# A change to a kernel

A Trainium2 kernel in raw Bass. Each change is traced through the code before it is run; then its result is given, and at the end why.

## The inputs

From the reference program:

~~~python
D_MODEL = 1024
BATCH = 1
SEQ = 1024
DEPTH = 1
GLA_HEADS = 4
GLA_DV = D_MODEL // GLA_HEADS
GLA_DK = GLA_DV // 2
GLA_RANK = 16
GLA_TAU = 16.0
GLA_CHUNK = 64
SWA_HD = 64
SWA_HEADS = D_MODEL // SWA_HD
SWA_KV_HEADS = 2
SWA_WINDOW = 128
ROPE_DIM = SWA_HD // 4
ROPE_THETA = 500000.0
D_FF = 2816
CONV_W = 3
N_BRANCH = 2
LN_EPS = 1e-5
RMS_EPS = 1e-6
ALPHA = (2.0 * DEPTH) ** 0.25
BETA = (8.0 * DEPTH) ** -0.25
N_MOD = 6
SPLITS = (
    GLA_HEADS * GLA_DK,
    GLA_HEADS * GLA_DK,
    GLA_HEADS * GLA_DV,
    GLA_HEADS * GLA_DV,
    GLA_RANK,
    SWA_HEADS * SWA_HD,
    SWA_KV_HEADS * SWA_HD,
    SWA_KV_HEADS * SWA_HD,
    N_BRANCH * D_MODEL,
)
D_IN = sum(SPLITS)
SPLIT_POINTS = tuple(int(v) for v in np.cumsum(SPLITS)[:-1])
_first_inputs = first_inputs
_narrow_inputs = first_inputs
DEPTH_2 = 2
GRID_W = 64
CTX_LEN = 256
N_EVEN = (DEPTH_2 + 1) // 2
N_ODD = DEPTH_2 // 2
NORM_EPS = 1e-6
ROPE_BASE = 10000.0
RET_HEADS = 8
RET_HD = 64
RWKV_HEADS = 8
def setup_inputs(seed=0):
    out = dict(first_inputs(seed))
    for name, value in second_inputs(seed + 1).items():
        if name != "x":
            out[name + "_2"] = value
    return out
def setup_inputs(seed=0):
    import zlib
    import numpy as np
    out = dict(_drawn_inputs(seed))
    spreads = {}
    factors = {}
    for name, (base, spread) in spreads.items():
        noise = np.random.default_rng([zlib.crc32(name.encode()), seed]).standard_normal(out[name].shape)
        drawn = base * np.exp(spread * noise) if base else spread * noise
        out[name] = __import__('jax').numpy.asarray(drawn.astype(out[name].dtype))
    for name, factor in factors.items():
        out[name] = (out[name] * factor).astype(out[name].dtype)
    return out
~~~

## The kernel

This version passes the check below. Parts that the changes do not touch are left out, as marked.

~~~python
import math
from collections import namedtuple
from contextlib import ExitStack, contextmanager
import numpy as np
import concourse.bass as bass
from concourse import mybir
F32 = mybir.dt.float32
I32 = mybir.dt.int32
U32 = mybir.dt.uint32
F32R = mybir.dt.float32r
ALU = mybir.AluOpType
ACT = mybir.ActivationFunctionType
AX_X = mybir.AxisListType.X
P = 128
D = 1024
KC = D // P
SEQ = 1024
NT = SEQ // P
CTX = 256
NTC = CTX // P
ALL = CTX + SEQ
# ... lines 22 to 25 left out
DMA = 16
# ... lines 27 to 30 left out
        def sb(label, shape, dt=F32):
            return mem.enter_context(nc.sbuf_tensor(f"{name}_{label}", shape, dt))
        def ps(label, shape=(P, 512), dt=F32):
# ... lines 34 to 124 left out
        acc = [ps(f"acc{i}") for i in range(nb)]
# ... lines 126 to 224 left out
def gemm_units(s, sb, ps, hi, lo, w, strips, plan):
# ... lines 226 to 230 left out
    acc = [ps(f"g_acc{i}") for i in range(2)]
# ... lines 232 to 235 left out
    first = [min(u for u in range(units) if plan[u].strip == st) for st in range(len(strips))] + [units]
    def ahead(u):
# ... lines 238 to 296 left out
def norm_stage(nc, name, ident, src, row0, ntiles, hT, tok0, norm=None, scale=None, shift=None, weight=None,
               res=None, gate=None, alpha=1.0, affine=None, keep=None, final=None, res_row0=0):
    eps2 = 1e-5 if norm == "ln" else 1e-6
    with stage(nc, name, "rows_in", "x_even", "x_odd", "r_even", "r_odd", "gated", "x_free", "chain", "xn", "turned", "ps_free", "var", "std", "kept_even", "kept_odd", "cols") as (block, s, sb, ps):
# ... lines 301 to 311 left out
        acc = [ps(f"acc{i}") for i in range(4)]
# ... lines 313 to 317 left out
        def _(act):
# ... lines 319 to 330 left out
            with act.Fori(0, ntiles // 2) as i:
                for par in range(2):
# ... lines 333 to 335 left out
                    if norm and final is None:
                        act.wait_ge(s.turned, 2 * i + par + 1)
                        for k in range(KC):
                            bank = 2 * par + k // 4
                            op = act.activation(hT[:, k, bass.ds(i * (2 * P) + (tok0 + par * P), P)],
                                                acc[bank][:, (k % 4) * P:(k % 4 + 1) * P], ACT.Identity,
                                                scale=cols[:, 0, k:k + 1], bias=cols[:, 1, k:k + 1])
# ... lines 343 to 451 left out
GH, GDK, GDV, CH = 4, 128, 256, 64
# ... lines 453 to 455 left out
def project_stage(nc, name, ident, parts, w, tiles, kinds, hi=None, lo=None, gates=None, alpha=1.0, affine=None, norm="rms", final=None):
# ... lines 457 to 462 left out
    with stage(nc, name, "const", "cols", "w_even", "w_odd", "w_hi", "w_lo", "x_even", "x_odd", "silu", "gated", "turned", "y_hi", "y_lo", "mm", "r_out", "r_free",
# ... lines 464 to 484 left out
        acc = [[ps(f"acc{i}{j}") for j in range(2)] for i in range(2)]
# ... lines 486 to 590 left out
        def _(act):
# ... lines 592 to 608 left out
            def step(what, t):
# ... lines 610 to 629 left out
                if what == "back" and hi is not None:
# ... lines 631 to 636 left out
                    for k in range(KC):
                        act.activation(h[:, k, :], pb[k // 4][:, (k % 4) * P:(k % 4 + 1) * P], ACT.Identity,
                                       scale=cols[:, m, 0, k:k + 1], bias=cols[:, m, 1, k:k + 1])
# ... lines 640 to 646 left out
        def _(dve):
# ... lines 648 to 684 left out
            def step(what, t):
# ... lines 686 to 695 left out
                if what == "norm":
# ... lines 697 to 709 left out
                    if t:
                        if hi is not None:
                            dve.wait_ge(s.back, t)
# ... lines 713 to 719 left out
                if what == "back" and hi is not None:
                    dve.wait_ge(s.h_hi, t + 1)
                    dve.tensor_tensor(lo[:, :, rows(tiles[t].row)], h[:], hi[:, :, rows(tiles[t].row)], ALU.subtract).then_inc(s.h_lo, 1)
# ... lines 723 to 732 left out
def gla_stage(nc, ident, P1, w_lr, b_lr, norm_g, t_prefix, t_suffix, t_causal, YB, Y1):
    with stage(nc, "gla", "const", "init", "x_even", "x_odd", "lrT", "lrT_c", "z", "abs", "ln1", "g", "turned", "gsum", "dmid",
# ... lines 735 to 870 left out
        def _(act):
# ... lines 872 to 881 left out
            def body(t, par, more):
# ... lines 883 to 887 left out
                act.activation(e_dn[:], dmid[:], ACT.Exp, scale=-1.0).then_inc(s.e_mid, 1)
# ... lines 889 to 916 left out
        def _(dve):
# ... lines 918 to 924 left out
            def decay(t):
                dve.wait_ge(s.ln1, t + 1)
                dve.scalar_tensor_tensor(g[:], pz[:], 0.0, za[:], ALU.min, ALU.subtract).then_inc(s.g, 1)
            def body(t, par, more=True):
# ... lines 929 to 934 left out
                dve.tensor_tensor(dmid[:], cum, mid[:].broadcast_to([P, 2 * GH, CH]), ALU.subtract).then_inc(s.dmid, 1)
                dve.wait_ge(s.turned, t + 1)
                scale = float(GDK) ** -0.5
# ... lines 938 to 986 left out
NEG = -1.0e30
ROPE_F = 8
# ... lines 989 to 994 left out
def swa_tables():
# ... lines 996 to 999 left out
    first = np.concatenate([np.full((P, P), NEG), cur], 1).astype(np.float32)
    freq = (500000.0 ** (-(np.arange(0, 16, 2, dtype=np.float32) / 16))).astype(np.float32)
    return mask, first, np.tile(freq, NT)[None, :]
# ... lines 1003 to 1026 left out
def in_stage(nc, ident, src, shift_scale, w_in, P1, pos, sinks, t_mask, t_first, t_freq, YB, conds, mods):
    with stage(nc, "g_in", "cond", "silu", "rows_in", "cols_T", "cols", "in_even", "in_odd", "var", "std", "xn", "in_T", "h", "h_hi", "h_lo",
# ... lines 1029 to 1039 left out
        ang = sb("ang", [P, NT, ROPE_F])
        turns = sb("turns", [P, NT, ROPE_F])
        arg = sb("arg", [P, 2, NT, 1, ROPE_F])
# ... lines 1043 to 1240 left out
        def _(act):
# ... lines 1242 to 1284 left out
            def unit(u):
# ... lines 1286 to 1288 left out
                if u == SWA_FROM - 2:
                    act.wait_ge(s.arg, 1)
                    act.activation(cs[:], arg[:], ACT.Sin).then_inc(s.table, 1)
                gemm.split_hi(act, gemm.ahead(u))
                gemm.evacuate_act(act, u)
            def first(t):
# ... lines 1295 to 1300 left out
        def _(dve):
# ... lines 1302 to 1318 left out
            def turn_in(t):
# ... lines 1320 to 1327 left out
                dve.tensor_tensor(lo[:, :, rows(t * P)], h, hi[:, :, rows(t * P)], ALU.subtract).then_inc(s.h_lo, 1)
# ... lines 1329 to 1355 left out
            def angles():
# ... lines 1357 to 1363 left out
                dve.sem_inc(s.arg, 1)
# ... lines 1365 to 1433 left out
            def first(t):
# ... lines 1435 to 1441 left out
def ffn_up_stage(nc, ident, hi, lo, w_up, conv_w, conv_b, fT):
    with stage(nc, "up", "taps_in", "taps_T", "taps", "w_in", "hi_done", "lo_done", "mm", "act_c", "conv", "gelu", "ps_free") as (block, s, sb, ps):
# ... lines 1444 to 1449 left out
        acc = [[ps(f"acc{i}{j}", [P, SEQ]) for j in range(2)] for i in range(2)]
# ... lines 1451 to 1489 left out
        def _(act):
# ... lines 1491 to 1496 left out
            def convolve(j, par):
                for side in range(2):
# ... lines 1499 to 1501 left out
                    act.activation(cv[:, side], acc[par][side][:], ACT.Identity, scale=taps[:, 2, col], bias=taps[:, 3, col]).then_inc(s.act_c, 1)
# ... lines 1503 to 1507 left out
        def _(dve):
# ... lines 1509 to 1514 left out
            def split_lo(j, par):
                dve.wait_ge(s.hi_done, j + 1)
                dve.tensor_tensor(w_lo[:, par], w_buf[:], w_hi[:, par], ALU.subtract).then_inc(s.lo_done, 1)
# ... lines 1518 to 1531 left out
U_RQ, U_RV, U_RZ, U_WZ, U_SHIFT, SHIFT_W, EVEN_IN = 0, 1024, 1536, 2048, 2560, 1792, 4352
HN, HD = 8, 64
BWD_ORDER = [1, 0] + list(range(NTA - 1, NTC - 1, -1))
def retention_tables():
# ... lines 1536 to 1538 left out
    ang = np.concatenate([(t // 64).astype(np.float32)[:, None] * inv, (t % 64).astype(np.float32)[:, None] * inv], -1).astype(np.float32)
# ... lines 1540 to 1548 left out
def retention_stage(nc, ident, U2, decay, t_rope, t_dist, t_qpos, t_kpos, YB2):
    with stage(nc, "ret", "const", "init", "dec", "exps", "dmat", "in0", "in1", "in2", "in3", "in4", "ropes_even", "ropes_odd", "rope_free", "k_dec", "kv",
# ... lines 1551 to 1585 left out
        def ahead(eng, front, back):
# ... lines 1587 to 1600 left out
        def _(sp):
# ... lines 1602 to 1614 left out
            def load_z(i, par):
                sp.dma_start(z[:, par], U2[rows(i * (2 * P) + par * P), U_RZ:U_WZ]).then_inc((s.z_even, s.z_odd)[par], DMA)
# ... lines 1617 to 1652 left out
        def _(pe):
# ... lines 1654 to 1680 left out
            def output(t, par):
# ... lines 1682 to 1686 left out
                for b in range(4):
                    pair = po[:, 2 * b:2 * b + 2, :].rearrange("p h d -> p (h d)")
# ... lines 1689 to 1697 left out
        def _(act):
# ... lines 1699 to 1701 left out
            act.wait_ge(s.dec, 1)
# ... lines 1703 to 1729 left out
        def _(dve):
# ... lines 1731 to 1739 left out
            dve.sem_inc(s.dec, 1)
# ... lines 1741 to 1820 left out
            ahead(dve, decays, norm_gate)
def shift_tables():
    at = np.arange(P)
    shift = 0.5 * (np.abs(at[:, None] - at[None, :]) == 1) - np.eye(P)
    ends = np.zeros((2, 3, P), np.float32)
# ... lines 1826 to 1834 stand in the diff
    def share(slot, slots, pieces):
        return range(slot * pieces // slots, (slot + 1) * pieces // slots) if 0 <= slot < slots else ()
# ... lines 1837 to 1849 stand in the diff
            yield "slot", SLOTS * t
            yield "okk", t
            yield "lora_end", t
            yield "lora_out", t
            if more:
                yield "shift", t + 1
            yield "slot", SLOTS * t + 1
            yield "bonus", t
            if more:
                yield "shift_out", t + 1
                yield "mix", t + 1
            yield "slot", SLOTS * t + 2
            if more:
                yield "low", t + 1
                yield "lora", t + 1
            yield "dirs", t
            yield "slot", SLOTS * t + 3
            yield "dots", t
        yield "spec_out", UNITS - 1
    def in_order(part):
        for what, n in order():
# ... lines 1871 to 1890 stand in the diff
        ends2 = sb("ends2", [2, 3, P])
        diff = sb("diff", [P, SHIFT_W])
        mu_r = sb("mu_r", [P, SHIFT_W])
        rowsb = {n: sb(n, [P, 512]) for n in ("kkr", "kar", "rkr")}
        b_rows = sb("b_rows", [P, 2, 2, 512])
# ... lines 1896 to 1899 left out
        td = sb("td", [P, 2, P])
        tT = sb("tT", [P, 2, P])
        sg = sb("sg", [P, 2, 2, 512])
        okk = sb("okk", [P, 2, 512])
        od = sb("od", [P, 2, 2, 3, 512])
# ... lines 1905 to 1924 stand in the diff
            def load_x(t):
                par = t % 2
                if t >= 2:
                    sp.wait_ge(s.k_done, t - 1)
                    sp.wait_ge((s.rv_even, s.rv_odd)[par], t // 2 * (2 * DMA))
                sp.dma_start(x[:, par], U2p[t * P + 1:(t + 1) * P + 1, U_SHIFT:EVEN_IN]).then_inc((s.x_even, s.x_odd)[par], DMA)
            def load_outside(t):
                if t:
                    sp.wait_ge(s.ring, 8 * (t - 1) + 4)
                for n, row in enumerate((t * P, (t + 1) * P + 1)):
                    sp.dma_start(outside[n:n + 1], U2p[row:row + 1, U_SHIFT:EVEN_IN]).then_inc(s.outside, DMA)
            def store_rv(t):
                par, tile = t % 2, slice(t * P, (t + 1) * P)
                sp.wait_ge(s.mixed, t + 1)
                sp.dma_start(PC[tile, 0:512], x[:, par, 0:512]).then_inc((s.rv_even, s.rv_odd)[par], DMA)
# ... lines 1940 to 1955 stand in the diff
                if what == "front":
                    load_x(0)
                    load_outside(0)
                    sp.dma_start(shift[:], t_shift).then_inc(s.front, DMA)
                    sp.dma_start(ends2[:], t_ends2).then_inc(s.front, DMA)
                    sp.dma_start(mu_r[:], mu.partition_broadcast(P)).then_inc(s.front, DMA)
                    load_x(1)
                    for dst, src in ((rowsb["kkr"], kk_w), (rowsb["kar"], ka), (rowsb["rkr"], rk)):
                        sp.dma_start(dst[:], src.partition_broadcast(P)).then_inc(s.const, DMA)
                    sp.dma_start(lw[:, 0], w2.rearrange("d r n -> (d r) n")).then_inc(s.const, DMA)
                    sp.dma_start(lw[:, 1], a2.rearrange("d r n -> (d r) n")).then_inc(s.const, DMA)
                    load_dec(0)
                    for d in range(2):
                        sp.dma_start(b_rows[:, 0, d], w0[d].partition_broadcast(P)).then_inc(s.const, DMA)
                        sp.dma_start(b_rows[:, 1, d], a0[d].partition_broadcast(P)).then_inc(s.const, DMA)
                    load_dec(1)
                if what == "mix":
                    if t + 1 < NTA:
                        load_outside(t + 1)
# ... lines 1975 to 1984 stand in the diff
                if what == "spec_out" and t % 4 == 3 and t // 4 + 2 < FCH:
                    load_w(t // 4 + 2)
            in_order(part)
            sp.wait_ge(s.rv_even, NTA // 2 * 2 * DMA)
            sp.wait_ge(s.rv_odd, NTA // 2 * 2 * DMA)
        @block.gpsimd
        def _(pool):
# ... lines 1992 to 1998 stand in the diff
                    pool.wait_ge(s.k_done, t + 1)
                    tile, done = slice(t * P, (t + 1) * P), (s.stored_even, s.stored_odd)[par]
# ... lines 2001 to 2010 stand in the diff
                    pool.dma_start(KS[o, fr * P:(fr + 1) * P, n * 2 * HYW:(n + 1) * 2 * HYW], so[:, par].rearrange("p a c -> p (a c)")).then_inc((s.ks_even, s.ks_odd)[par], DMA)
            in_order(part)
# ... lines 2013 to 2020 stand in the diff
                if what == "sine":
                    wt, src = ((w1s, feats[0:33]), (w2s, hid))[t]
                    if t == 0:
                        pe.wait_ge(s.f_const, 4 * DMA)
                    else:
                        pe.wait_ge(s.sine, 1)
                    for hf in range(2):
# ... lines 2028 to 2050 stand in the diff
                    for n in range(2):
                        op = pe.transpose(pt[:, n, :], td[:, n, :], ident[:])
                    op.then_inc(s.turned, 1)
                if what == "shift":
                    if t == 0:
                        pe.wait_ge(s.front, 3 * DMA)
                    pe.wait_ge((s.x_even, s.x_odd)[t % 2], (t // 2 + 1) * DMA)
                    pe.wait_ge(s.outside, (t + 1) * (2 * DMA))
                    kind = 1 if t == NTC - 1 else 2 if t == NTC else 0
                    for n, (c, e) in enumerate(PARTS):
                        use = 8 * t + n
                        if use >= 3:
                            pe.wait_ge(s.freed, use - 2)
                        bank = ring[use % 3][:, 0:e - c]
                        pe.matmul(bank, shift[:], x[:, t % 2, c:e], start=True, stop=False)
                        pe.matmul(bank, ends2[:, kind], outside[:, c:e], start=False, stop=True).then_inc(s.ring, 1)
                if what in ("lora", "lora_end"):
                    if t == 0:
                        pe.wait_ge(s.const, 9 * DMA)
                    pe.wait_ge(s.tT, t + 1)
                    for n, d in ((0, 0), (0, 1), (1, 0)) if what == "lora" else ((1, 1),):
                        use, half = 8 * t + 4 + 2 * n + d, slice(d * 64, (d + 1) * 64)
                        pe.wait_ge(s.freed, use - 2)
                        pe.matmul(ring[use % 3][:], tT[half, n, :], lw[half, n, :], start=True, stop=True).then_inc(s.ring, 1)
            in_order(part)
        @block.scalar
        def _(act):
            for n, v in enumerate((b1, f1, b2, f2)):
                act.dma_start(cols[:, n:n + 1], v.rearrange("(p a) -> p a", a=1), allow_slow_non_contiguous=True).then_inc(s.f_cols, DMA)
            def part(what, t):
                par = t % 2
                if what == "sine":
                    act.wait_ge(s.arg, t + 1)
                    act.activation(hid, arg, ACT.Sin).then_inc(s.sine, 1)
                if what == "low":
                    act.wait_ge(s.mixed, t + 1)
                    if t:
                        act.wait_ge(s.turned, t)
                    act.activation(td[:, 0, :], x[:, par, 1536:1664], ACT.Tanh)
                    act.activation(td[:, 1, :], x[:, par, 1664:1792], ACT.Copy)
                    act.drain()
                    act.sem_inc(s.tanh, 1)
                    if t:
                        act.wait_ge(s.ring, 8 * t)
                    act.wait_ge(s.turned, t + 1)
                    act.activation(tT[:], pt[:], ACT.Copy).then_inc(s.tT, 1)
                if what == "norm":
                    act.wait_ge(s.norm_sq, t + 1)
                    act.activation(ss[:], ss[:], ACT.Sqrt).then_inc(s.root, 1)
                if what == "lora_out":
                    act.wait_ge(s.lora_b, t + 1)
                    act.activation(sg[:], sg[:], ACT.Sigmoid).then_inc(s.sig, 1)
                if what == "spec_out":
                    act.wait_ge(s.s_mm, t + 1)
                    if t >= 2:
                        act.wait_ge(s.s_out, t - 1)
                    act.activation(odd[:, par], acc[:, 2 * par + 1], ACT.Copy).then_inc(s.odd_out, 1)
            in_order(part)
        @block.vector
        def _(dve):
            kf = kk[:].rearrange("p h d -> p (h d)")
# ... lines 2112 to 2122 stand in the diff
                    halves = lambda v: v.rearrange("p (a c) -> p a c", a=2)
                    dve.tensor_scalar(halves(ang), acc[0:64, 0:2], cols[:, 2 * t:2 * t + 1], cols[:, 2 * t + 1:2 * t + 2], ALU.add, ALU.mult)
                    dve.drain()
                    reduced_sine(dve, arg, ang, turns, 0.0)
                    dve.sem_inc(s.arg, 1)
                if what == "shift_out":
                    if t == 0:
                        dve.wait_ge(s.front, 3 * DMA)
                    for n, (c, e) in enumerate(PARTS):
                        use = 8 * t + n
                        dve.wait_ge(s.ring, use + 1)
                        dve.tensor_tensor(diff[:, c:e], ring[use % 3][:, 0:e - c], mu_r[:, c:e], ALU.mult).then_inc(s.freed, 1)
# ... lines 2135 to 2155 left out
                if what == "lora_out":
                    for n in range(2):
                        for d in range(2):
                            use = 8 * t + 4 + 2 * n + d
                            dve.wait_ge(s.ring, use + 1)
                            dve.tensor_tensor(sg[:, n, d], ring[use % 3][:], b_rows[:, n, d], ALU.add).then_inc(s.freed, 1)
# ... lines 2162 to 2165 left out
                if what == "dirs":
# ... lines 2167 to 2171 left out
                    for d in range(2):
                        dve.scalar_tensor_tensor(sg[:, 1, d], sg[:, 1, d], 1.0, rowsb["kar"][:], ALU.subtract, ALU.mult)
# ... lines 2174 to 2176 left out
                    dve.drain()
                if what == "dots":
                    dve.tensor_tensor(kf, od[:, par, 0, 1], od[:, par, 1, 1], ALU.add)
                    dve.drain()
                    dve.tensor_tensor(kk[:], kk[:], sq[:], ALU.mult)
# ... lines 2182 to 2207 stand in the diff
                        dve.wait_ge((s.ks_even, s.ks_odd)[par], t // 2 * DMA)
                    dve.tensor_tensor(so[:, par, 0], acc[:, 2 * par], odd[:, par], ALU.add)
                    dve.tensor_tensor(so[:, par, 1], acc[:, 2 * par], odd[:, par], ALU.subtract)
                    dve.drain()
                    dve.sem_inc(s.s_out, 1)
            in_order(part)
# ... lines 2214 to 2225 left out
        before = (j < t) if d == 0 else (j > t)
# ... lines 2227 to 2241 left out
def rwkv_stage(nc, ident, PC, PD, t_sums, t_ends, t_pairs, t_level, t_eye16, AD, TD, RW):
# ... lines 2243 to 2263 left out
    def tokens(i, d):
# ... lines 2265 to 2269 left out
    with stage(nc, "rwkv", "const", "init", "in_f", "in_b", "v_f", "v_b", "gsum", "exps", "late", "ew", "turned0", "turned1", "turned_out", "cleared", "amat", "a_out", "mc",
# ... lines 2271 to 2294 left out
        T = sb("T", [P, HN, HD])
# ... lines 2296 to 2313 left out
        def _(sp):
# ... lines 2315 to 2319 left out
            def part(what, n, i, d):
                if what == "load_in":
                    tile = tokens(i, d)
                    wait(sp, s.gsum, (n - 1) * 3)
                    wait(sp, s.ew, n)
                    wait(sp, s.late, n - 1)
                    done = (s.in_f, s.in_b)[d]
                    sp.dma_start(xd[:, d].rearrange("p a n -> p (a n)"), PD[d, tile, :]).then_inc(done, DMA)
                    sp.dma_start(xr[:], PC[tile, 0:512]).then_inc(done, DMA)
                    sp.dma_start(xk[:], PC[tile, 1024:1536]).then_inc(done, DMA)
                    if n == 0:
                        sp.wait_ge(s.init, 1)
                        for k in range(2):
                            for c in range(2):
                                for g, rs in enumerate(halves):
                                    sp.dma_start(half(TD[c][k], g), T0[rs, k]).then_inc(s.zeroed, DMA)
                        sp.wait_ge(s.zeroed, 8 * DMA)
                if what == "load_v":
                    wait(sp, s.m_mm, n - 3)
                    wait(sp, s.o_mm, n - 3)
                    sp.dma_start(v[:, n % 4], PC[tokens(i, d), 512:1024]).then_inc((s.v_f, s.v_b)[d], DMA)
                if what == "tri_out":
                    sp.wait_ge(s.a_out, n * HN + HN)
                    wait(sp, (s.dg_f, s.dg_b)[d], i * DMA)
                    for g, rs in enumerate(halves):
                        sp.dma_start(half(AD[d], g), A[rs, n % 4, :, 0, rs]).then_inc((s.a_st_f, s.a_st_b)[d], DMA)
                if what == "tri_in":
                    sp.wait_ge((s.a_st_f, s.a_st_b)[d], (i + 1) * (2 * DMA))
                    wait(sp, s.solved, n - 1)
                    wait(sp, s.flipped, n - 1)
                    sp.dma_start(dg[:, d], blocks(AD[d])).then_inc((s.dg_f, s.dg_b)[d], DMA)
                if what == "inv_out":
                    wait(sp, (s.t_in_f, s.t_in_b)[d], i * (4 * DMA))
                    sp.wait_ge(s.solved, n + 1)
                    sp.dma_start(blocks(TD[d][0]), inv[:, d, 0]).then_inc((s.t_st_f, s.t_st_b)[d], DMA)
                    sp.wait_ge(s.flipped, n + 1)
                    sp.dma_start(blocks(TD[d][1]), inv[:, d, 1]).then_inc((s.t_st_f, s.t_st_b)[d], DMA)
                if what == "inv_in":
                    sp.wait_ge((s.t_st_f, s.t_st_b)[d], (i + 1) * (2 * DMA))
                    if n >= 2:
                        sp.wait_ge(s.tt_out, (n - 2) * (NL - 1) + 1)
                    for k, dst in enumerate((T0, TT0)):
                        for g, rs in enumerate(halves):
                            sp.dma_start(dst[rs, d], half(TD[d][k], g)).then_inc((s.t_in_f, s.t_in_b)[d], DMA)
            in_order(part)
        @block.gpsimd
        def _(pool):
# ... lines 2367 to 2370 left out
            def part(what, n, i, d):
                if what == "late_keys":
                    pool.wait_ge((s.in_f, s.in_b)[d], (i + 1) * (3 * DMA))
                    pool.wait_ge(s.exps, 2 * n + 2)
                    wait(pool, s.m_mm, n - 3)
                    pool.tensor_tensor(lat[:, n % 4, 0], xd[:, d, 2], ex[:, 3], ALU.mult)
                    pool.tensor_tensor(lat[:, n % 4, 1], xd[:, d, 1], ex[:, 3], ALU.mult)
                    pool.drain()
                    pool.sem_inc(s.late, 1)
                if what == "out_out":
                    pool.wait_ge(s.o_out, n + 1)
                    pool.dma_start(RW[d, tokens(i, d), :], O[:, d]).then_inc((s.stored_f, s.stored_b)[d], DMA)
# ... lines 2383 to 2386 left out
        def _(pe):
            pe.wait_ge(s.const, 5 * DMA)
            def part(what, n, i, d):
# ... lines 2390 to 2402 left out
                if what in ("turn0", "turn1"):
                    first, turned = (0, s.turned0) if what == "turn0" else (2, s.turned1)
# ... lines 2405 to 2490 left out
        def _(act):
            act.wait_ge(s.init, 1)
            def part(what, n, i, d):
# ... lines 2494 to 2558 left out
        def _(dve):
# ... lines 2560 to 2577 left out
            def part(what, n, i, d):
# ... lines 2579 to 2635 left out
def rwkv_out_stage(nc, RW, PC, U2, ln_w, ln_b, YB2):
    with stage(nc, "rwo", "const", "x_even", "x_odd", "bonus", "y_done", "center", "sq", "var", "std", "silu", "stored_even", "stored_odd") as (block, s, sb, ps):
# ... lines 2638 to 2649 left out
        def _(sp):
            sp.dma_start(w_r[:], ln_w.partition_broadcast(P)).then_inc(s.const, DMA)
            sp.dma_start(b_r[:], ln_b.partition_broadcast(P)).then_inc(s.const, DMA)
            def load(i, par):
# ... lines 2654 to 2659 left out
                sp.dma_start(v[:, par].rearrange("p h d -> p (h d)"), PC[t, 512:1024]).then_inc(done, DMA)
                sp.dma_start(dot[:, par, :, 0], PC[t, 1536:1536 + HN]).then_inc(done, DMA)
# ... lines 2662 to 2703 left out
        def _(dve):
            dve.wait_ge(s.const, 2 * DMA)
            with dve.Fori(0, NTA // 2) as i:
                for par in range(2):
# ... lines 2708 to 2717 left out
                    dve.tensor_tensor(h0, h0, mean[:].broadcast_to([P, HN, HD]), ALU.subtract).then_inc(s.center, 1)
# ... lines 2719 to 2736 left out
HYW = 512
NFREQ = SEQ
HALF = NFREQ // 2
FCH = HALF // P
GRID_C, GRID_R = 64, 16
WIN_R, WIN_C = 8, 16
def hyena_tables():
# ... lines 2744 to 2746 left out
    ang = (np.float32(2.0 * math.pi / SEQ) * np.arange(SEQ, dtype=np.float32)[:, None] * bands[None]).astype(np.float32)
    feats = np.concatenate([t, np.cos(ang), -np.sin(ang)], -1).astype(np.float32).T.copy()
# ... lines 2749 to 2751 left out
    both = np.stack([np.cos(th), np.sin(th)], 1).astype(np.float32)
    both = both.reshape(NT // 2, P, 2, 2, FCH, P)
# ... lines 2754 to 2757 left out
    before, behind = np.ones((P, NT), np.float32), np.ones((P, NT), np.float32)
    before[0, 0] = 0.0
# ... lines 2760 to 2913 left out
def conv_stage(nc, name, t_fwd, t_inv, zin, KS, gate, bias, ZO):
    with stage(nc, name, "z_in", "b_in", "f_even", "f_odd", "k_even", "k_odd", "fwd_mm", "odd_out", "read", "prod", "mixed", "i_even", "i_odd",
# ... lines 2916 to 2920 left out
        odd = sb("odd", [P, 2, HYW])
        zz = sb("zz", [P, 2, 2, HYW])
# ... lines 2923 to 2927 left out
        acc = [[[ps(f"acc{i}{n}{r}") for r in range(2)] for n in range(2)] for i in range(2)]
        yac = acc[0][0]
        @block.sync
        def _(sp):
# ... lines 2932 to 2934 left out
            for f in range(FCH):
                if f >= 2:
                    sp.wait_ge(s.fwd_mm, (f - 1) * 2)
                sp.dma_start(w[:, f % 2], t_fwd[f]).then_inc((s.f_even, s.f_odd)[f % 2], DMA)
                if f >= 2:
                    sp.wait_ge(s.prod, f - 1)
                sp.dma_start(ks[:, f % 2].rearrange("p n a c -> p (n a c)"), KS[f * P:(f + 1) * P, :]).then_inc((s.k_even, s.k_odd)[f % 2], DMA)
# ... lines 2942 to 2990 left out
        def _(act):
            for f in range(FCH):
                for n in range(2):
# ... lines 2994 to 2996 left out
                    act.activation(odd[:, n], acc[f % 2][n][1][:], ACT.Copy).then_inc(s.odd_out, 1)
        @block.vector
        def _(dve):
            for f in range(FCH):
                par = f % 2
                for n in range(2):
                    dve.wait_ge(s.odd_out, 2 * f + n + 1)
# ... lines 3004 to 3015 left out
                first, second = prod[:, par, 0], prod[:, par, 1]
# ... lines 3017 to 3044 left out
def na_stage(nc, ident, U3, KV3, BIAS, NA):
# ... lines 3046 to 3051 left out
    with stage(nc, "na", "init", "k_in", "q_in", "v_in", "b_in", "turned", "qk_out", "q_bd", "s_mm", "s_done", "neg_max", "probs",
# ... lines 3053 to 3090 left out
        def _(sp):
# ... lines 3092 to 3100 left out
            sp.dma_start(vl[:, NT:2 * NT - 1], U3[GRID_C:SEQ - GRID_C, O_NV:O_NZ].rearrange("(t p) c -> p t c", p=P)).then_inc(s.v_in, DMA)
# ... lines 3102 to 3109 left out
        def _(pe):
# ... lines 3111 to 3124 left out
            def step(u, par, at):
                if active(at, 0):
# ... lines 3127 to 3132 left out
                    pe.matmul(pS[par][:, WK:NK], qbd[:, par], kT[:, bass.ds(col, CTX)], start=True, stop=True).then_inc(s.s_mm, 1)
# ... lines 3134 to 3180 left out
        def _(dve):
# ... lines 3182 to 3194 left out
            def step(u, par, at):
                if active(at, 0):
                    _, _, off = place(u)
                    if at is None or u + 1 < NU:
                        if at != 0:
                            dve.wait_ge(s.s_mm, u)
                        spread(u + 1, 1 - par)
                    dve.wait_ge(s.s_mm, u + 1)
# ... lines 3203 to 3225 left out
def tables():
    prefix, suffix, causal = gla_tables()
    mask, first, freq = swa_tables()
    rope, dist, q_pos, k_pos = retention_tables()
    shift, ends2 = shift_tables()
    sums, ends, pairs, level, eye16 = rwkv_tables()
    feats, decay, fwd, inv = hyena_tables()
# ... lines 3233 to 3258 left out
def program(nc, T):
    def scratch(name, *shape):
        return nc.dram_tensor(name, shape, F32, kind="Internal").ap()
# ... lines 3262 to 3265 left out
    U2p = scratch("U2p", ALL + 2, EVEN_IN)
    U2 = U2p[1:ALL + 1, :]
    YB2 = scratch("YB2", ALL, D)
    PC, PD = scratch("PC", ALL, 3 * 512 + HN), scratch("PD", 2, ALL, 3 * 512)
    RW = scratch("RW", 2, ALL, 512)
    AD = [scratch(f"AD{d}", HN * NB * (BASE * HD + BASE)) for d in range(2)]
    TD = [[scratch(f"TD{d}{k}", HN * NB * (BASE * HD + BASE)) for k in range(2)] for d in range(2)]
    H1 = scratch("H1", SEQ, D)
    U3p = scratch("U3p", SEQ + 2, ODD_IN)
# ... lines 3275 to 3281 stand in the diff
    part1 = lambda n: mod1[0, n * D:(n + 1) * D]
    part2 = lambda layer, who, n: mod2[layer, who, n * D:(n + 1) * D]
    with nc.sbuf_tensor("ident", [P, P], F32) as ident:
        start_stage(nc, ident, T["t_eye"], (U2p, U3p))
        ada_stage(nc, [([T["c"][0]], T["w_ada"][0][:, 0:2 * D], T["b_ada"][0][0:2 * D], mod1[:, 0:2 * D])])
        rest = [((0,), T["w_ada"][0][:, c:c + MOD_W], T["b_ada"][0][c:c + MOD_W], mod1[:, c:c + MOD_W]) for c in range(2 * D, 6 * D, MOD_W)]
        rest += [((1, 2), T["ada_w_2"][n][:, c:c + MOD_W], T["ada_b_2"][n][c:c + MOD_W], mod2[n][:, c:c + MOD_W]) for n in range(2) for c in range(0, 3 * D, MOD_W)]
        in_stage(nc, ident, x, mod1[0, 0:2 * D], T["w_in"][0], P1, T["positions"][0], T["swa_sinks"][0], T["t_mask"], T["t_first"], T["t_freq"], YB,
# ... lines 3290 to 3292 left out
        with ExitStack() as behind:
# ... lines 3294 to 3298 left out
            gemm_stage(nc, "g_down", fT, None, FC, NT, T["w_down"][0], D1, width=256)
        with split_pair(nc, "h3", ALL) as (hi, lo):
          with nc.sbuf_tensor("h3T", [P, KC, ALL], F32) as hT:
            norm_stage(nc, "n3", ident, X1, 0, NT, hT, CTX, norm="rms", scale=part2(0, 0, 1), shift=part2(0, 0, 0), weight=T["norm_w_2"][0],
                       res=D1, gate=part1(5), alpha=ALPHA, affine=(T["ln2_g"][0], T["ln2_b"][0]), keep=X2)
            norm_stage(nc, "n3c", ident, ctx, 0, NTC, hT, 0, norm="rms", scale=part2(0, 1, 1), shift=part2(0, 1, 0), weight=T["norm_w_2"][0])
            split_stage(nc, "h3s", hT, hi, lo, KC)
          gemm_stage(nc, "g_even", hi, lo, KC, NTA, T["even_w_in_2"][0], U2, width=384)
# ... lines 3307 to 3313 stand in the diff
          project_stage(nc, "proj2", ident, [YB2], T["even_w_out_2"][0],
                        [Tile(t * P, tile(ctx, t), 1, None) for t in range(NTC)] + [Tile(CTX + t * P, tile(X2, t), 0, tile(H1, t)) for t in range(NT)],
                        [Kind(part2(0, who, 2), part2(1, who, 1), part2(1, who, 0), T["norm_w_2"][1]) for who in range(2)], hi, lo)
          odd_stage(nc, ident, hi, lo, T["odd_w_in_2"][0], U3, U3p, KV3, T["hy_conv_w_2"][0], T["hy_conv_b_2"][0], T["t_edges_seq"], VX,
                    T["na_rpb_2"][0], T["t_hot"], BIAS)
        for order, (zin, zout) in enumerate(((VX[:, 0:HYW], Z1), (Z1, Z2))):
            conv_stage(nc, f"conv{order}", T["t_fwd"], T["t_inv"], zin, KS[order], VX[:, (order + 1) * HYW:(order + 2) * HYW], T["hy_bias_2"][0, order], zout)
# ... lines 3321 to 3323 left out
def kernel(**inputs):
# ... lines 3325 to 3327 left out
    arrays, T = {}, {}
    for name, a in list(inputs.items()) + list(tables().items()):
        a = np.ascontiguousarray(a)
        arrays[f"in_{name}"] = a
        T[name] = nc.dram_tensor(f"in_{name}", a.shape, mybir.dt.from_np(a.dtype), kind="ExternalInput").ap()
    T["out"] = nc.dram_tensor("out_y", (1, SEQ, D), F32, kind="ExternalOutput").ap()
# ... lines 3334 to 3336 left out
~~~

## The check

Each version is built for the chip and then run in the instruction-level simulator with its race detector on. The run must end, and the outputs must be finite and agree with the reference within bounds. A version can fail by a data race, a semaphore race, a deadlock, NaN or inf, wrong values, a read of memory that it has not written, or a refusal by the build. The simulator fills memory that was never written with NaN and refuses most reads of bytes that still belong to an earlier tile.

## Change 1, to the kernel above

~~~diff
--- before.py
+++ after.py
@@ -1826,9 +1826,9 @@
     ends[0, 0:2, 0] = 0.5
     ends[1, (0, 2), P - 1] = 0.5
     return shift.astype(np.float32), ends
-def rwkv_prep_stage(nc, ident, U2p, mu, w0, w2, a0, a2, kk_w, ka, rk, t_shift, t_ends2, PC, PD, t_feats, t_decay, w1, b1, f1, w2h, b2, f2, w3, FS, t_fwd, KS):
+def rwkv_prep_stage(nc, ident, U2p, mu, w0, w2, a0, a2, kk_w, ka, rk, t_shift, t_ends2, PC, PD, t_feats, t_decay, w1, b1, f1, w2h, b2, f2, w3, t_fwd, KS):
     SLOTS = 4
-    FILTER_SLOTS, SPEC_FROM = 3 * SLOTS, 4 * SLOTS + 1
+    FILTER_SLOTS, SPEC_FROM = 6, 7
     UNITS = 2 * FCH * 2
     SPEC_SLOTS = NTA * SLOTS - SPEC_FROM
     PARTS = ((0, 512), (512, 1024), (1024, 1536), (1536, SHIFT_W))
@@ -1837,13 +1837,14 @@
     def order():
         yield "front", 0
         yield "sine", 0
-        yield "sine", 1
-        yield "filter", 0
         yield "shift", 0
         yield "shift_out", 0
         yield "mix", 0
+        yield "sine", 1
         yield "low", 0
         yield "lora", 0
+        yield "pair", 0
+        yield "filter", 0
         for t in range(NTA):
             more = t + 1 < NTA
             yield "norm", t
@@ -1871,20 +1872,18 @@
             if what != "slot":
                 part(what, n)
                 continue
-            for k in share(n, FILTER_SLOTS, 2 * NT):
-                part("sum" if k % 2 else "scale", k // 2)
-                if k % 2 == 0 and k // 2 + 1 < NT:
-                    part("filter", k // 2 + 1)
-            if n == FILTER_SLOTS:
-                part("load_z", 0)
+            for k in share(n, FILTER_SLOTS, NT):
+                part("scale", k)
+                if k + 1 < NT:
+                    part("filter", k + 1)
             for k in share(n - SPEC_FROM, SPEC_SLOTS, UNITS):
                 if k:
                     part("spec_out", k - 1)
                 part("spec", k)
     with stage(nc, "prep", "front", "const", "x_even", "x_odd", "outside", "mixed", "norm_sq", "root", "tanh", "turned", "tT",
                "ring", "freed", "lora_b", "sig", "k_done", "rv_even", "rv_odd", "stored_even", "stored_odd",
-               "f_const", "f_cols", "h_mm", "arg", "sine", "dec_even", "dec_odd", "w3_mm", "scaled", "f_done", "fs0", "fs1",
-               "z0_in", "z1_in", "w_even", "w_odd", "s_mm", "odd_out", "s_out", "ks_even", "ks_odd") as (block, s, sb, ps):
+               "f_const", "f_cols", "h_mm", "arg", "sine", "dec_even", "dec_odd", "paired", "first", "w3_mm", "scaled",
+               "w_even", "w_odd", "s_mm", "odd_out", "s_out", "ks_even", "ks_odd") as (block, s, sb, ps):
         x = sb("x", [P, 2, SHIFT_W])
         outside = sb("outside", [2, SHIFT_W])
         shift = sb("shift", [P, P])
@@ -1905,20 +1904,18 @@
         dots = sb("dots", [P, 2, HN])
         pt = ps("pt", [P, 2, P])
         ring = [ps(f"ring{n}") for n in range(3)]
-        z = sb("z", [P, 2, 8 * SEQ])
-        feats, ang, turns, arg, hid = (z[0:64, 0, n * SEQ:(n + 1) * SEQ] for n in range(5))
-        w3s = z[0:64, 0, 5 * SEQ:7 * SEQ]
-        dec = z[:, 0, 7 * SEQ:8 * SEQ].rearrange("p (b c) -> p b c", b=2)
-        zz = z[:].rearrange("p o (r t a c) -> p o r t a c", r=2, t=NT // 2, a=2)
+        z = sb("z", [P, 2, 2, NT // 2, 2, HYW])
+        ws = sb("ws", [P, 6 * SEQ])
+        feats, ang, turns, arg, hid = (ws[0:64, n * SEQ:(n + 1) * SEQ] for n in range(5))
+        w3p = ws[0:64, SEQ:3 * SEQ]
+        dec = ws[:, 5 * SEQ:6 * SEQ].rearrange("p (b c) -> p b c", b=2)
+        w = ws[:, 0:4 * SEQ].rearrange("p (b k n q) -> p b k n q", b=2, k=NT, n=2)
+        so = ws[:, 4 * SEQ:6 * SEQ].rearrange("p (b a c) -> p b a c", b=2, a=2)
+        w3s = sb("w3s", [64, 2 * SEQ])
         w1s = sb("w1s", [33, 64])
         w2s = sb("w2s", [64, 64])
         cols = sb("cols", [64, 4])
-        first = sb("first", [P, 1])
-        f = sb("f", [P, 4, HYW])
-        fo = sb("fo", [P, 4, HYW])
-        w = sb("w", [P, 2, NT, 2, P])
         odd = sb("odd", [P, 2, HYW])
-        so = sb("so", [P, 2, 2, HYW])
         acc = ps("acc", [P, 4, HYW])
         @block.sync
         def _(sp):
@@ -1940,16 +1937,12 @@
                 sp.dma_start(PC[tile, 512:1024], x[:, par, 1024:1536]).then_inc((s.rv_even, s.rv_odd)[par], DMA)
             def load_dec(k):
                 if k >= 2:
-                    sp.wait_ge(s.scaled, k - 1)
-                sp.dma_start(dec[:, k % 2], t_decay[k * P:(k + 1) * P, :]).then_inc((s.dec_even, s.dec_odd)[k % 2], DMA)
-            def load_z(o):
-                sp.wait_ge((s.fs0, s.fs1)[o], NT * DMA)
-                if o == 0:
-                    sp.wait_ge(s.scaled, NT)
-                for r in range(2):
-                    sp.dma_start(zz[:, o, r], FS[o].rearrange("(t p r) (a c) -> r p t a c", p=P, r=2, a=2)[r]).then_inc((s.z0_in, s.z1_in)[o], DMA)
+                    sp.wait_ge(s.scaled, 4 * (k - 1))
+                sp.dma_start(dec[:, k % 2], t_decay.rearrange("(t p r) c -> t r p c", p=P, r=2)[k // 2, k % 2]).then_inc((s.dec_even, s.dec_odd)[k % 2], DMA)
             def load_w(c):
-                if c >= 2:
+                if c < 2:
+                    sp.wait_ge(s.scaled, 4 * NT)
+                else:
                     sp.wait_ge(s.s_mm, 4 * (c - 1))
                 sp.dma_start(w[:, c % 2], t_fwd[c]).then_inc((s.w_even, s.w_odd)[c % 2], DMA)
             def part(what, t):
@@ -1975,10 +1968,8 @@
                     store_rv(t)
                 if what == "scale" and t + 2 < NT:
                     load_dec(t + 2)
-                if what == "load_z":
+                if what == "scale" and t == NT - 1:
                     load_w(0)
-                    load_z(0)
-                    load_z(1)
                     load_w(1)
                 if what == "dots" and t + 2 < NTA:
                     load_x(t + 2)
@@ -1992,7 +1983,7 @@
             pool.dma_start(feats[0:33], t_feats).then_inc(s.f_const, DMA)
             pool.dma_start(w1s[:], w1).then_inc(s.f_const, DMA)
             pool.dma_start(w2s[:], w2h).then_inc(s.f_const, DMA)
-            pool.dma_start(w3s, w3).then_inc(s.f_const, DMA)
+            pool.dma_start(w3s[:], w3).then_inc(s.f_const, DMA)
             def part(what, t):
                 par = t % 2
                 if what == "dots":
@@ -2001,10 +1992,6 @@
                     pool.dma_start(PC[tile, 1024:1536], okk[:, par]).then_inc(done, DMA)
                     pool.dma_start(PC[tile, 1536:], dots[:, par]).then_inc(done, DMA)
                     pool.dma_start(PD[:, tile, :].rearrange("d p n -> p d n"), od[:, par].rearrange("p d a n -> p d (a n)")).then_inc(done, DMA)
-                if what == "sum":
-                    pool.wait_ge(s.f_done, t + 1)
-                    for n in range(2):
-                        pool.dma_start(FS[n, t * P:(t + 1) * P, :], fo[:, 2 * n:2 * n + 2].rearrange("p a c -> p (a c)")).then_inc((s.fs0, s.fs1)[n], DMA)
                 if what == "spec_out":
                     pool.wait_ge(s.s_out, t + 1)
                     fr, o, n = t // 4, t // 2 % 2, t % 2
@@ -2013,8 +2000,6 @@
             for par in range(2):
                 pool.wait_ge((s.stored_even, s.stored_odd)[par], NTA // 2 * (3 * DMA))
                 pool.wait_ge((s.ks_even, s.ks_odd)[par], UNITS // 2 * DMA)
-            pool.wait_ge(s.fs0, NT * DMA)
-            pool.wait_ge(s.fs1, NT * DMA)
         @block.tensor
         def _(pe):
             def part(what, t):
@@ -2028,23 +2013,23 @@
                         op = pe.matmul(acc[0:64, hf], wt[:], src[:, hf * HYW:(hf + 1) * HYW], start=True, stop=True)
                     op.then_inc(s.h_mm, 1)
                 if what == "filter":
-                    pe.wait_ge(s.sine, 2)
-                    if t:
-                        pe.wait_ge(s.scaled, t)
+                    pe.wait_ge(s.paired, 1)
+                    tokens = hid.rearrange("p (t q r) -> p t r q", q=P, r=2)[:, t // 2, t % 2]
                     for n in range(4):
-                        op = pe.matmul(acc[:, n], hid[:, t * P:(t + 1) * P], w3s[:, n * HYW:(n + 1) * HYW], start=True, stop=True)
-                    op.then_inc(s.w3_mm, 1)
+                        if t:
+                            pe.wait_ge(s.scaled, 4 * (t - 1) + n + 1)
+                        pe.matmul(acc[:, n], tokens, w3p[:, n * HYW:(n + 1) * HYW], start=True, stop=True).then_inc(s.w3_mm, 1)
                 if what == "spec":
                     c, o, n = t // 4, t // 2 % 2, t % 2
-                    pe.wait_ge((s.z0_in, s.z1_in)[o], 2 * DMA)
                     pe.wait_ge((s.w_even, s.w_odd)[c % 2], (c // 2 + 1) * DMA)
                     if t >= 2:
                         pe.wait_ge(s.s_out, t - 1)
                     else:
-                        pe.wait_ge(s.scaled, NT)
+                        pe.wait_ge(s.scaled, 4 * NT)
+                        pe.wait_ge(s.first, 1)
                     for r in range(2):
                         for k in range(NT // 2):
-                            op = pe.matmul(acc[:, 2 * n + r], w[:, c % 2, r * (NT // 2) + k, n, :], zz[:, o, r, k, n, :], start=k == 0, stop=k == NT // 2 - 1)
+                            op = pe.matmul(acc[:, 2 * n + r], w[:, c % 2, r * (NT // 2) + k, n, :], z[:, o, r, k, n, :], start=k == 0, stop=k == NT // 2 - 1)
                     op.then_inc(s.s_mm, 1)
                 if what == "low":
                     pe.wait_ge(s.tanh, t + 1)
@@ -2112,11 +2097,6 @@
             def part(what, t):
                 par = t % 2
                 r, k = x[:, par, 0:512], x[:, par, 512:1024]
-                if what == "front":
-                    dve.memset(first[:], 1.0)
-                    dve.drain()
-                    dve.memset(first[0:1, :], 0.0)
-                    dve.drain()
                 if what == "sine":
                     dve.wait_ge(s.f_cols, 4 * DMA)
                     dve.wait_ge(s.h_mm, t + 1)
@@ -2182,26 +2162,30 @@
                     dve.drain()
                     dve.tensor_reduce(dots[:, par], kk[:], AX_X, ALU.add).then_inc(s.k_done, 1)
                     dve.drain()
+                if what == "pair":
+                    dve.wait_ge(s.f_const, 4 * DMA)
+                    dve.wait_ge(s.sine, 2)
+                    for o in range(2):
+                        ahead, back = (w3s[:, (2 * o + n) * HYW:(2 * o + n + 1) * HYW] for n in range(2))
+                        dve.tensor_tensor(w3p[:, 2 * o * HYW:(2 * o + 1) * HYW], ahead, back, ALU.add)
+                        dve.tensor_tensor(w3p[:, (2 * o + 1) * HYW:(2 * o + 2) * HYW], ahead, back, ALU.subtract)
+                    dve.drain()
+                    dve.sem_inc(s.paired, 1)
                 if what == "scale":
                     dve.wait_ge((s.dec_even, s.dec_odd)[par], (t // 2 + 1) * DMA)
-                    dve.wait_ge(s.w3_mm, t + 1)
                     for n in range(4):
-                        dve.tensor_tensor(f[:, n], acc[:, n], dec[:, par], ALU.mult)
-                    dve.drain()
-                    dve.sem_inc(s.scaled, 1)
+                        dve.wait_ge(s.w3_mm, 4 * t + n + 1)
+                        dve.tensor_tensor(z[:, n // 2, t % 2, t // 2, n % 2], acc[:, n], dec[:, par], ALU.mult).then_inc(s.scaled, 1)
                     if t == 0:
-                        for n in (1, 3):
-                            dve.tensor_scalar(f[:, n], f[:, n], first[:, 0:1], None, ALU.mult)
                         dve.drain()
-                if what == "sum":
-                    if t:
-                        dve.wait_ge(s.fs0, t * DMA)
-                        dve.wait_ge(s.fs1, t * DMA)
-                    for n in range(2):
-                        dve.tensor_tensor(fo[:, 2 * n], f[:, 2 * n], f[:, 2 * n + 1], ALU.add)
-                        dve.tensor_tensor(fo[:, 2 * n + 1], f[:, 2 * n], f[:, 2 * n + 1], ALU.subtract)
-                    dve.drain()
-                    dve.sem_inc(s.f_done, 1)
+                        for o in range(2):
+                            both = z[0:1, o, 0, 0]
+                            dve.tensor_tensor(odd[0:1, o], both[:, 0], both[:, 1], ALU.add)
+                            dve.drain()
+                            for n in range(2):
+                                dve.tensor_scalar(both[:, n], odd[0:1, o], 0.5, None, ALU.mult)
+                        dve.drain()
+                        dve.sem_inc(s.first, 1)
                 if what == "spec_out":
                     dve.wait_ge(s.odd_out, t + 1)
                     if t >= 2:
@@ -3275,7 +3259,7 @@
     U3 = U3p[1:SEQ + 1, :]
     KV3 = scratch("KV3", CTX, 1024)
     VX = scratch("VX", SEQ, 3 * HYW)
-    FS, KS = scratch("FS", 2, SEQ, 2 * HYW), scratch("KS", 2, HALF, 4 * HYW)
+    KS = scratch("KS", 2, HALF, 4 * HYW)
     Z1, Z2, NA = (scratch(n, SEQ, HYW) for n in ("Z1", "Z2", "NA"))
     BIAS = scratch("BIAS", HN * (2 * WIN_R - 1), GRID_C * GRID_C)
     x, ctx = T["x"][0], T["ctx_2"][0]
@@ -3307,7 +3291,7 @@
         retention_stage(nc, ident, U2, T["ret_decay_2"][0], T["t_rope"], T["t_dist"], T["t_qpos"], T["t_kpos"], YB2)
         rwkv_prep_stage(nc, ident, U2p, T["rw_mu_2"][0], T["rw_w0_2"][0], T["rw_w2_2"][0], T["rw_a0_2"][0], T["rw_a2_2"][0], T["rw_kk_2"][0],
                         T["rw_ka_2"][0], T["rw_rk_2"][0].rearrange("h d -> (h d)"), T["t_shift"], T["t_ends2"], PC, PD, T["t_feats"], T["t_decay"], T["hy_w1_2"][0], T["hy_b1_2"][0], T["hy_f1_2"][0], T["hy_w2_2"][0],
-                        T["hy_b2_2"][0], T["hy_f2_2"][0], T["hy_w3_2"][0], FS, T["t_fwd"], KS)
+                        T["hy_b2_2"][0], T["hy_f2_2"][0], T["hy_w3_2"][0], T["t_fwd"], KS)
         rwkv_stage(nc, ident, PC, PD, T["t_sums"], T["t_ends"], T["t_pairs"], T["t_level"], T["t_eye16"], AD, TD, RW)
         rwkv_out_stage(nc, RW, PC, U2, T["rw_ln_w_2"][0], T["rw_ln_b_2"][0], YB2)
         with split_pair(nc, "h4", ALL) as (hi, lo):
~~~

### Trace

1. Diff inventory.
- Signature, call and `program`: `FS` goes; `KS` and `t_fwd` stay.
- `FILTER_SLOTS, SPEC_FROM = 6, 7`, formerly 12 and 17.
- `order()`: "sine" 1 moves after "mix" 0; "pair" and "filter" 0 follow "lora" 0.
- Slot expansion: "scale" and "filter" only, no "sum" or "load_z".
- Semaphores: `paired`, `first` added; `f_done`, `fs0`, `fs1`, `z0_in`, `z1_in` removed.
- Buffers: `z` is 6-D; `ws` holds feats, ang, turns, arg, hid, `w3p`, `dec`, `w`, `so`; `w3s` stands alone; `f`, `fo` and the tile `first` go.
- SP: `load_dec` strides rows, `load_w` waits on `scaled`.
- Pool: `w3s[:]` load, FS stores and final waits removed.
- PE: strided `tokens`, per-bank waits; spec reads `z`.
- DVE: "pair", new "scale", fix of row 0, no "front" or "sum".

2. Arguments and names. The definition ends `w3, t_fwd, KS`, and so does the call. All printed uses of FS, `fo` and the old `first` tile are removed. `s.first` is declared. Closed.

3. Space. Old w, f, fo and so were 16+8+8+8 = 40 KiB per partition. New ws is 6144*4 = 24 KiB and w3s 8 KiB. z is 2*2*4*2*512*4 = 64 KiB, as before. The total falls. PSUM: pt 1 bank, ring 3, acc 4, which is 8.

4. Slots. `share(n, 6, 8)` gives slot 0: {0}; 1: {1}; 2: {2,3}; 3: {4}; 4: {5}; 5: {6,7}. SPEC_SLOTS is 40-7 = 33 and UNITS is 16: slot 9 gives unit 0, and slot 39 gives unit 15. "spec_out" 15 follows at the end. All scales precede the first spec, and every unit occurs once.

5. Overlays in `ws`, in floats: feats 0-1023, ang 1024-2047, turns 2048-3071, arg 3072-4095, hid 4096-5119, dec 5120-6143. w3p is 1024-3071, w 0-4095, so 4096-6143.
Can w3p overwrite live ang or turns? They belong to DVE's sine part. "pair" runs after sine 1 on DVE and waits `s.sine` 2, which follows ACT's wait for `s.arg` 2. The end of `reduced_sine` is left out; the increment of `arg` directly after it relies on it in either version. feats and arg lie outside w3p. Closed on the printed waits.

6. Does `load_w(0)` or `load_w(1)` destroy w3p, feats or arg early? Both wait `s.scaled` 4*NT = 32. DVE's 32nd product waits `w3_mm` 32, so every filter matmul has read w3p. feats was read before `h_mm` 1, which DVE waited for; arg was read before `sine` 2, which DVE waited for in "pair". The feats DMA finished before PE's wait on `f_const` 4*DMA, and DVE waits for it too. Ordered.

7. `so` over hid and dec. The first `so` write is in "spec_out" 0, after DVE passed `w3_mm` 32, so the reads of hid are done. `so[:, 1]` covers dec, last read by DVE's own scale 7, and every load of dec has been waited for by `dec_even`/`dec_odd`. Drains stand between. No outside reader is left.

8. dec loads. load_dec(2) waits `scaled` 4, after all four products of t=0; load_dec(3) waits 8; load_dec(7) waits 24, the end of t=5. DVE waits (t//2+1)*DMA for the parity: t=6 needs 4 loads of the even half, 0, 2, 4, 6. Two loads of one parity are never in flight together, since the second waits for products that waited for the first. No semaphore race.

9. Filter handshake. PE at t=0 increments `w3_mm` 1..4 after `paired`. At t=1, bank n waits `scaled` n+1, the product that read it. At t=7 it waits 24+n+1. DVE at t waits 4t+n+1. May PE and DVE meet in one bank? PE on bank n of t+1 needs DVE finished with bank n of t, and DVE reads only a completed bank. The Trainium skill's PSUM page makes bank × quadrant the unit of collision; the two sides are on different banks. The sine results in acc banks 0 and 1 were consumed before `arg` 2, hence before `paired`.

10. Deadlock in the new prologue. PE: sine 0, shift 0, sine 1, low 0, lora 0, filter 0. DVE: sine 0, shift_out 0, mix 0, sine 1, pair. ACT: sine 0, sine 1, low 0.
PE shift part n=3 waits `freed` 1, given by shift_out after DVE's sine 0, which needs `h_mm` 1 already issued. PE sine 1 waits `sine` 1. DVE sine 1 waits `h_mm` 2. ACT sine 1 follows, then low. PE lora uses 4, 5, 6 wait `freed` 2, 3, 4, all from shift_out 0. Filter 0 waits `paired`, which needs no later PE work. Ring and freed counts are unchanged. No cycle.

11. Deadlock in the slots. Slot 0: DVE scale 0 needs filter 0, done in the prologue; PE filter 1 waits `scaled` 1..4 from DVE in the same slot. PE lora_end 0 waits `freed` 5, from lora_out, which DVE reaches after scale 0. SP slot 0 blocks on `scaled` 4, with the loads for DVE's earlier work issued in "front". Slot 5: DVE scale 6 uses filter 6 of slot 4, PE filter 7 follows, SP waits 32; dec 7 was issued at scale 5 in slot 4. SP holds nothing that DVE needs for scale 7. w loads follow, and slot 9 waits for them. Progress continues.

12. Layout. `tokens` takes rows 256*(t//2)+2q+t%2, a [64,128] view of step 2 in the free dimension. `t_decay.rearrange("(t p r) c -> t r p c")[k // 2, k % 2]` picks the same rows. The write goes to `z[:, n // 2, t % 2, t // 2, n % 2]`: order, r, tile, sum or difference. The old DMA view of FS had "(t p r)" rows and (a c) columns, so spec's `z[:, o, r, k, n, :]` finds the same contents. Both operands start at partition 0 with K=64 and N=512.

13. Algebra. Formerly (f0*dec ± f1*dec); now (w3 ahead ± w3 back) through hid, times dec. Equal up to fp32 rounding, since dec is shared by all four groups. Is w3s loaded before "pair"? `dve.wait_ge(s.f_const, 4 * DMA)` covers exactly four Pool loads.

14. Row 0. The old mask zeroed groups 1 and 3 in token 0, so both sum and difference were ahead. Token 0 is partition 0 of r=0, tile 0, hence `z[0:1, o, 0, 0]`. Sum plus difference is 2*ahead, times 0.5 gives ahead. A drain separates the products from the add, the add from the two scales, and the scales from `sem_inc(s.first, 1)`. This meets the VectorE page's warning that program order alone does not make a same-engine read-after-write safe.

15. Borrowing `odd`. DVE's scratch in `odd[0:1, o]` could meet ACT's write of `odd[:, par]`. ACT waits `s_mm` 1, which PE increments after `pe.wait_ge(s.first, 1)`. For unit 1 the same holds. Ordered.

16. Spec's first reads of z. Units 0 and 1 wait `scaled` 32 and `first` 1; later units follow on PE. All 16 (o, r, tile, a) blocks per partition get written: t%2 and t//2 cover r and tile, n covers o and a. Nothing unwritten is read. z has no later writer.

17. Teardown. The removed FS waits guarded only FS stores; KS and PC/PD waits stay, and the last w loads are waited for by PE. `load_w(2)` still waits `s_mm` 4.

18. Weighing. No fault was followed to a failure. The riskiest new access is `load_w` landing on w3p inside `ws`, closed by `sp.wait_ge(s.scaled, 4 * NT)` behind DVE's wait on `w3_mm` 32. Remaining doubt lies in the unprinted `reduced_sine` and mix lines. The forecast is a pass.

Verdict before the run: it passes the check (chance of passing: 88 in 100).

### Result

The version deadlocked.

~~~text
DeadlockException: Deadlock detected!
simulate(): machine quiescent with 22 timeline(s) still parked — deadlock:
  core 0 I-16719: parked on SemWait { wait: SyncWait { sync_type: semaphore, id: 130, ant_name: Some("prep_scaled"), wait_mode: sem_ge_imm, wait_value: Some(32), wait_reg: None }, receive_overhead_ns: 0 }
  core 0 I-16805: parked on SemWait { wait: SyncWait { sync_type: semaphore, id: 115, ant_name: Some("prep_k_done"), wait_mode: sem_ge_imm, wait_value: Some(2), wait_reg: None }, receive_overhead_ns: 8 }
  core 0 I-17009: parked on SemWait { wait: SyncWait { sync_type: semaphore, id: 112, ant_name: Some("prep_freed"), wait_mode: sem_ge_imm, wait_value: Some(17), wait_reg: None }, receive_overhead_ns: 29 }
  core 0 I-17419: parked on SemWait { wait: SyncWait { sync_type: semaphore, id: 105, ant_name: Some("prep_mixed"), wait_mode: sem_ge_imm, wait_value: Some(3), wait_reg: None }, receive_overhead_ns: 4 }
  core 0 I-17779: parked on SemWait { wait: SyncWait { sync_type: semaphore, id: 129, ant_name: Some("prep_w3_mm"), wait_mode: sem_ge_imm, wait_value: Some(29), wait_reg: None }, receive_overhead_ns: 7 }
[cut]
~~~

## Trying a fix

The timeline parked at `prep_w3_mm` 29 is DVE in "scale" 7: 4*7+0+1. The one at `prep_freed` 17 is PE in "shift" 2, piece 3: use 8*2+3 = 19, less 2. `share(5, 6, 8)` is {6, 7}, so slot 5 holds scale 6, filter 7 and scale 7. Slot 5 follows "shift" 2 and precedes "shift_out" 2. PE therefore needs `shift_out` 2 before it reaches filter 7, while DVE needs filter 7 before it reaches `shift_out` 2. SP's wait for `scaled` 32 follows from this. The setting `FILTER_SLOTS` = 6 set it off. Slot 2 also holds two scales, harmlessly, after "shift_out" 1. A repair must put each filter one slot before its scale; eight slots do that for all tiles without changing the shift handshake.

~~~diff
--- before.py
+++ after.py
@@ -1829,5 +1829,5 @@
 def rwkv_prep_stage(nc, ident, U2p, mu, w0, w2, a0, a2, kk_w, ka, rk, t_shift, t_ends2, PC, PD, t_feats, t_decay, w1, b1, f1, w2h, b2, f2, w3, t_fwd, KS):
     SLOTS = 4
-    FILTER_SLOTS, SPEC_FROM = 6, 7
+    FILTER_SLOTS, SPEC_FROM = 8, 7
     UNITS = 2 * FCH * 2
     SPEC_SLOTS = NTA * SLOTS - SPEC_FROM
~~~

With eight slots, slot n holds scale n and, up to slot 6, filter n+1, so after filter 0, which the prologue issues, DVE finds each filter issued in the slot before, ahead of any shift that stands between the two slots. Scale 7 moves to slot 7. The spec share still gives unit 0 to slot 9, after `load_w(0)` and `load_w(1)`, and unit 15 to slot 39. No buffer changes. The remaining risk is a fault in the overlays or numerics that the deadlock hid; those orders hold on the printed lines. Chance of passing: 91 in 100.

The patched version passed the check.

The run confirms that eight filter slots remove the cycle, and the check found no later fault behind it; the patched version was not run on a chip. The patch cures the fault and gives up the packing into six slots. "A repair must put each filter one slot before its scale" is too strict: slot 2 is harmless. Nor is filter 0 in a slot; the prologue issues it. By `share`, seven slots would pair scales only in slot 6, after "shift_out" 2 (untried).

## Why change 1 failed

The rule comes from the code: each engine runs its parts in the order of `order()`, so a part may not wait for work that the other engine issues only after a wait on a still later part of the first. The kernel sets these semaphores itself, so a chip would hang too (not run there).

Before the change, scale and sum alternated over 12 slots, at most two pieces each. No slot held two scales, so each scale's filter came from an earlier slot or, for scale 0, from the prologue.

The trace in hindsight. Step 11 went wrong: "Slot 5: DVE scale 6 uses filter 6 of slot 4, PE filter 7 follows". It assumed that PE could enter slot 5 unhindered, and left out the shift that `order()` puts before that slot and the "bonus" and "shift_out" that come after it.

Step 10 had already noted that part n=3 waits for the first `freed` of its own tile's shift_out. It tested this only in the prologue, where no scale stands between shift and shift_out. It was not repeated for tile 2.

Step 4 had listed slot 5 as {6, 7}, and that table holds. "Progress continues" and step 18's forecast are false. Step 16 also miscounts: (o, r, tile, a) gives 2\*2\*4\*2 = 32 blocks, not 16, matching the 32 products; its conclusion that all are written stands.

To carry over. When work is packed more densely into slots interleaved with a ring handshake, check every slot between a producer's blocking use and the part that frees it: nothing that the freeing engine waits for there may depend on an instruction that the blocked engine issues after its blocking use, in that slot or later.
